# Hybrid layer step: windowed attention, chunk mixing, gated linear attention, projections

A Trainium2 kernel in Tile, and a series of changes to it. Each change is traced through the code, then its result is given.

The kernel takes a 2048-token prompt and eight sample rows through three branches A, B and C and a final output projection. Each slice of `w_in` is loaded, measured by `sq`, given a scale by `sq2`, and scaled and cut into two fp16 halves by `split`, and TensorE then multiplies it by the prompt in three passes. The Python code emits units in a fixed order, and `tick` advances a model clock that pops deferred steps from the time-sorted list `EV`, so preparation and attention steps are traced in among the units. On-chip tiles come from tagged pools with few buffers, such as `slot`, `yy`, `pha` and the PSUM tags `pp` and `mx`. Tile orders instructions by the data they share and by the release of those buffers, so a value must be written earlier in the trace than it is read.

## The inputs

The reference program's inputs, by name, type and shape:

~~~text
x_prompt: float32 [1, 2048, 1024]
x_sample: float32 [8, 1, 1024]
state_swa_k: float32 [1, 8, 128, 2, 64]
state_swa_v: float32 [1, 8, 128, 2, 64]
state_gla: float32 [1, 8, 4, 64, 128]
rel_bias: float32 [32, 8]
norm_g: float32 [1, 1024]
w_in: float32 [1, 1024, 4368]
sinks: float32 [1, 8]
spatial_w: float32 [1, 8, 128, 128]
spatial_b: float32 [1, 8, 128]
chunk_ln_g: float32 [1, 512]
chunk_ln_b: float32 [1, 512]
gla_w_up: float32 [1, 16, 256]
gla_b_up: float32 [1, 256]
gla_norm_g: float32 [1, 512]
w_out: float32 [1, 1536, 1024]
final_norm_g: float32 [1024]
~~~

## The kernel

This version passes the check below. Parts that the changes do not touch are left out, as marked.

~~~python
import bisect
import math
from contextlib import ExitStack
import concourse.bass as bass
import concourse.tile as tile
from concourse import mybir
from concourse._compat import with_exitstack
from concourse.masks import make_identity
F32 = mybir.dt.float32
F16 = mybir.dt.float16
BF16 = mybir.dt.bfloat16
I32 = mybir.dt.int32
U32 = mybir.dt.uint32
AF = mybir.ActivationFunctionType
ALU = mybir.AluOpType
AX = mybir.AxisListType
PSUM = bass.MemoryType.PSUM
DRAM = bass.MemoryType.DRAM
SEQ = 2048
NB = 8
DM = 1024
DMIX = 1536
EPS = 1e-6
NCH = 8
CT = SEQ // NCH
NTILE = SEQ // 128
QS = 2.0 ** -15
PBIAS = 14.0 * math.log(2.0)
ETAB = 384
OFF = {}
# ... lines 31 to 35 left out
DIN = _o
@with_exitstack
def hybrid_step_kernel(ctx: ExitStack, tc: tile.TileContext, I, O):
    nc = tc.nc
    V, S, G, PE, SP = nc.vector, nc.scalar, nc.gpsimd, nc.tensor, nc.sync
    cst = ctx.enter_context(tc.tile_pool(name="cst", bufs=1))
    sm = ctx.enter_context(tc.tile_pool(name="sm", bufs=4))
    hp_ = ctx.enter_context(tc.tile_pool(name="hT", bufs=8))
    sl_ = ctx.enter_context(tc.tile_pool(name="slot", bufs=4))
    one = ctx.enter_context(tc.tile_pool(name="one", bufs=1))
    wk = ctx.enter_context(tc.tile_pool(name="wk", bufs=2))
    psp = ctx.enter_context(tc.tile_pool(name="psp", bufs=4, space=PSUM))
    psm = ctx.enter_context(tc.tile_pool(name="psm", bufs=4, space=PSUM))
    dr = ctx.enter_context(tc.tile_pool(name="dr", bufs=1, space=DRAM))
    cnt = [0]
    ONE = ("sinkc", "selc", "sw0", "sla", "slx", "sqd", "ski", "spr")
    TWO = ()
    VTB = 7
    FLD = 2.0
    MA0, MAD, MAS, MAP = 17, 6.5, 2.5, 21
    HT0, HTD, HTL = 22, 11, 18
    WB = {"pha": 1, "phb": 1, "yy": 6}
# ... lines 58 to 60 left out
    def small(shape, dt=F32, tag=None):
        w = 1
        for d in shape[1:]:
            w *= d
        return sm.tile(shape, dt, tag=tag or f"sm{w}", name=nm("sm"), bufs=1 if tag in ONE else 2 if tag in TWO else 8 if w <= 16 else 4)
    def pbank():
        return psp.tile([128, 512], F32, tag="pp", name=nm("pp"))
    def mbank():
        return psm.tile([128, 512], F32, tag="mx", name=nm("mx"))
    def hbuf(shape, dt):
        return hp_.tile(shape, dt, tag="hT", name=nm("hb"))
    def slot(shape, dt):
        return sl_.tile(shape, dt, tag="slot", name=nm("sl"))
    def w4(tag, shape, dt=F32):
        return wk.tile(shape, dt, tag=tag, name=nm(tag), bufs=WB.get(tag, 2))
    y_d = dr.tile([SEQ + NB, DMIX], F32, name="y_d")
    e_d = dr.tile([8, ETAB], F32, name="e_d")
    hs_d = dr.tile([16, DM], F16, name="hs_d")
    ys_d = dr.tile([16, DMIX], F16, name="ys_d")
    sp_d = dr.tile([NB, DIN], F32, name="sp_d")
    w_in = I["w_in"][0]
    w_out = I["w_out"][0]
    xp = I["x_prompt"][0]
    xs = I["x_sample"].rearrange("b t d -> (b t) d")
    ident = cst.tile([128, 128], F32, name="ident")
    ones = cst.tile([128, 128], F32, name="ones")
    upm = cst.tile([128, 128], F32, name="upm")
    gcol = cst.tile([128, 8], F32, name="gcol")
    gmax2 = cst.tile([128, 1], F32, name="gmax2")
    sinkb = cst.tile([128, 8], F32, name="sinkb")
    hs = cst.tile([128, 8, 32], F16, name="hs")
    selg = cst.tile([128, 8], F32, name="selg")
    LR = cst.tile([128, NTILE, 16], F32, name="LR")
    invs = cst.tile([128, 16], F32, name="invs")
    scal = cst.tile([128, 16], F32, name="scal")
    bup = cst.tile([128, 2], F32, name="bup")
    CHB = {1: 10, 2: 3, 4: 4}
    def chain(p, n):
        t = sm.tile([p, 8 * n], F32, tag=f"ch{n}", name=nm("ch"), bufs=CHB[n])
        return [t[:, i * n:(i + 1) * n] for i in range(8)]
    def rsqrt(ch, n):
        v, vh, y, b = ch[0], ch[1], ch[2], ch[3]
        V.tensor_scalar(out=vh, in0=v, scalar1=-0.5, scalar2=None, op0=ALU.mult)
        V.tensor_scalar(out=y.bitcast(I32), in0=v.bitcast(I32), scalar1=1, scalar2=None, op0=ALU.logical_shift_right)
        V.tensor_scalar(out=y.bitcast(I32), in0=y.bitcast(I32), scalar1=-1.0, scalar2=float(0x5F3759DF),
                        op0=ALU.mult, op1=ALU.add)
# ... lines 107 to 114 left out
    def pow2_scale(ch, base_inv, s_out, inv_out):
        T, e = ch[0].bitcast(I32), ch[1].bitcast(I32)
        V.tensor_scalar(out=e, in0=T, scalar1=24, scalar2=None, op0=ALU.logical_shift_right)
        si, ii = ch[2].bitcast(I32), ch[3].bitcast(I32)
        V.tensor_scalar(out=si, in0=e, scalar1=-1.0, scalar2=205.0, op0=ALU.mult, op1=ALU.add)
        V.tensor_scalar(out=ii, in0=e, scalar1=1.0, scalar2=float(base_inv), op0=ALU.mult, op1=ALU.add)
        V.tensor_scalar(out=s_out.bitcast(I32), in0=si, scalar1=23, scalar2=None, op0=ALU.logical_shift_left)
        V.tensor_scalar(out=inv_out.bitcast(I32), in0=ii, scalar1=23, scalar2=None, op0=ALU.logical_shift_left)
    SL = {}
    LOADP = {}
    INVI = {}
    def prep_slice(name, idx, cols, stage, dst, nload=1):
        n = sum(w for _, w in cols)
        inv = invs[:, idx:idx + 1]
        INVI[name] = inv
        st = {}
        def load_part(a, b):
            if "sg" not in st:
                st["sg"] = stage()
            for ap, k0, k1 in st["sg"]:
                lo, hi = max(a, k0), min(b, k1)
                c = 0
                for off, w in cols:
                    if lo < hi:
                        SP.dma_start(out=ap[:, lo - k0:hi - k0, c:c + w],
                                     in_=w_in[lo * 128:hi * 128, off:off + w].rearrange("(k p) n -> p k n", p=128))
                    c += w
        def load():
            for a in range(0, 8, 2):
                load_part(a, a + 2)
        def sq():
            st["dst"] = dst()
            SL[name] = st["dst"]
            acc = small([128, 4])
            for ap, k0, k1 in st["sg"]:
                for k in range(k0, k1, 2):
                    jk = st["dst"][:, 0, k:k + 2, :].bitcast(BF16)
                    S.activation(out=jk, in_=ap[:, k - k0:k - k0 + 2], func=AF.Square, accum_out=acc[:, k // 2:k // 2 + 1])
            st["acc"] = acc
        def sq2():
            acc = st["acc"]
            ps = mbank()
            tc.keep_in_program_order(PE.matmul(ps[:, 0:4], ones, acc, start=True, stop=True))
            ch = chain(128, 1)
            V.tensor_reduce(out=ch[5], in_=ps[:, 0:4], axis=AX.X, op=ALU.add)
            V.tensor_scalar(out=ch[0], in0=ch[5], scalar1=gmax2, scalar2=2e-20, op0=ALU.mult, op1=ALU.max)
            s = ch[4]
            pow2_scale(ch, 39, s, inv)
            gs = sm.tile([128, 8], F32, tag="gs", name=nm("gs"), bufs=3)
            V.tensor_scalar(out=gs, in0=gcol, scalar1=s, scalar2=None, op0=ALU.mult)
            st["gs"] = gs
        def split(a, b):
            def f():
                for ap, k0, k1 in st["sg"]:
                    for k in range(max(a, k0), min(b, k1)):
                        src = ap[:, k - k0, :]
                        hi = st["dst"][:, 0, k, :]
                        lo = st["dst"][:, 1, k, :]
                        gk = st["gs"][:, k:k + 1]
                        S.activation(out=hi, in_=src, func=AF.Copy, scale=gk)
                        V.scalar_tensor_tensor(out=lo, in0=src, scalar=gk, in1=hi, op0=ALU.mult, op1=ALU.subtract)
            return f
        LOADP[name] = [(lambda a=a: load_part(a, a + 2)) for a in range(0, 8, 2)]
        return [load, sq, sq2, split(0, 4), split(4, 8)]
    def stage_h(n):
        def f():
            return [(hbuf([128, 4, n], F32), 0, 4), (hbuf([128, 4, n], F32), 4, 8)]
        return f
    def stage_slot(n):
        def f():
            return [(slot([128, 8, n], F32), 0, 8)]
        return f
    def dst_slot(n):
        return lambda: slot([128, 2, 8, n], F16)
    def dst_one(n):
        return lambda: one.tile([128, 2, 8, n], F16, tag="s1", name=nm("s1"))
# ... lines 191 to 194 left out
    def x_bufs(j):
        if not xst:
            xst[0], xst[1] = slot([128, 4096], F32), slot([128, 4096], F32)
        b = xst[j // 2][:, (j % 2) * 2048:(j % 2 + 1) * 2048]
# ... lines 199 to 218 left out
    def hs_prep():
# ... lines 220 to 225 left out
        h16 = sm.tile([128, 8, 16], F16, tag="h16", name="h16", bufs=1)
# ... lines 227 to 231 left out
    EV = []
    def at(t, *fs):
        for f in fs:
            cnt[0] += 1
            bisect.insort(EV, (t, cnt[0], f))
    def tick(cols):
        now[0] += cols / 2400.0
        while EV and EV[0][0] <= now[0]:
            EV.pop(0)[2]()
    COST = {"unit_va": 24 * 144, "unit_k": 24 * CT, "unit_q": 24 * CT, "unit_qkc": 24 * CT, "unit_f": 36 * 512}
    PASSES = ((0, 0), (0, 1), (1, 0))
# ... lines 243 to 263 left out
    scolA = cst.tile([128, 4, 8], F32, name="scolA")
    scolC = cst.tile([128, 4, 8], F32, name="scolC")
    slr = cst.tile([16, 8], F32, name="slr")
    def four_way(ps, n, lhs, ws):
        for i, w in enumerate(ws):
            g = 32 * (i % 4)
            PE.matmul(ps[g:g + 32, :n], lhs(i), w, start=(i < 4), stop=(i >= len(ws) - 4))
    def sample_proj(name, n, outs, keep=None):
        w = SL[name]
        inv = INVI[name]
        m = n % 128
        ps = mbank()
        four_way(ps, min(n, 512), lambda i: hs[:, i // 2, :], [w[:, i % 2, i // 2, 0:n] for i in range(16)])
        part = w4("yy", [128, 512])
        S.activation(out=part[:, :n], in_=ps[:, :n], func=AF.Copy, scale=inv)
        if keep is not None or m:
            p2 = mbank()
            cols = range(n // 128) if keep is not None else ()
            for ct in cols:
                PE.matmul(p2[:, ct * 8:ct * 8 + 8], part[:, ct * 128:(ct + 1) * 128], selg, start=True, stop=True)
            if keep is not None:
                V.tensor_copy(out=keep.rearrange("p a b -> p (a b)"), in_=p2[:, 0:32])
            if m:
                PE.matmul(p2[:m, 32:40], part[:, n - m:n], selg, start=True, stop=True)
                V.tensor_copy(out=slr, in_=p2[:m, 32:40])
        if outs:
            p3 = mbank()
            nf = n - m
            PE.matmul(p3[:8, :nf], selg, part[:, :nf], start=True, stop=True)
            row = w4("yy", [8, 512])
            S.copy(row[:, :nf], p3[:8, :nf])
            for a, b, off in outs:
                SP.dma_start(out=sp_d[:, off:off + b - a], in_=row[:, a:b])
    BM = {}
    def startup_consts():
        G.memset(ones, 1.0)
        make_identity(nc, ident)
        SP.dma_start(out=gcol, in_=I["norm_g"][0].rearrange("(k p) -> p k", p=128))
        gm = small([128, 1])
        V.tensor_reduce(out=gm, in_=gcol, axis=AX.X, op=ALU.max, apply_absolute_value=True)
        ps = mbank()
        PE.matmul(ps[:1, 0:128], gm, ident, start=True, stop=True)
        m1 = small([1, 1])
        V.tensor_reduce(out=m1, in_=ps[:1, 0:128], axis=AX.X, op=ALU.max)
        ps2 = mbank()
        PE.matmul(ps2[:, 0:1], ones[0:1, :], m1, start=True, stop=True)
        g1 = small([128, 1])
        V.tensor_copy(out=g1, in_=ps2[:, 0:1])
        V.scalar_tensor_tensor(out=gmax2, in0=g1, scalar=2.0, in1=g1, op0=ALU.mult, op1=ALU.mult)
    lc = {}
    def lc_load():
        SP.dma_start(out=upm, in_=I["c_up"])
        SP.dma_start(out=sinkb, in_=bass.AP(tensor=I["sinks"].tensor, offset=0, ap=[[0, 128], [1, 8]]))
        SP.dma_start(out=bup, in_=I["gla_b_up"][0].rearrange("(k p) -> p k", p=128))
        relx = sm.tile([33, 8], F32, tag="relx", name="relx", bufs=1)
        G.memset(relx, 1.0)
        SP.dma_start(out=relx[0:32, :], in_=I["rel_bias"])
        oh = w4("yy", [33, ETAB])
        SP.dma_start(out=oh, in_=I["c_oh"])
        lc["fl"] = small([128, 128])
        SP.dma_start(out=lc["fl"], in_=I["c_flip"])
        lc["relx"], lc["oh"] = relx, oh
    def lc_bias():
        ps = mbank()
        PE.matmul(ps[:8, :ETAB], lc["relx"], lc["oh"], start=True, stop=True)
        et = w4("yy", [8, ETAB])
        V.tensor_copy(out=et, in_=ps[:8, :ETAB])
        SP.dma_start(out=e_d, in_=et)
        BM["t"] = one.tile([128, 8, 256], F32, tag="bm", name="BM")
        for half in range(2):
            lc[half] = w4("Lp", [128, 4, 256])
            SP.dma_start(out=lc[half], in_=bass.AP(tensor=e_d.tensor, offset=half * 4 * ETAB,
                                                   ap=[[1, 128], [ETAB, 4], [1, 256]]))
    def lc_bm(half):
        def f():
            for q in range(2):
                ps = mbank()
                PE.matmul(ps, lc["fl"], lc[half][:, 2 * q:2 * q + 2, :].rearrange("p a b -> p (a b)"),
                          start=True, stop=True)
                V.tensor_scalar(out=BM["t"][:, half * 4 + 2 * q:half * 4 + 2 * q + 2, :].rearrange("p a b -> p (a b)"),
                                in0=ps, scalar1=rS, scalar2=-3e38, op0=ALU.mult, op1=ALU.max)
# ... lines 345 to 348 left out
    hgA = scal[:, 2:3]
    cB = scal[:, 3:4]
    hgB = scal[:, 4:5]
    cq = scal[:, 5:6]
    hgC = scal[:, 6:7]
    def consts_A0():
        V.tensor_scalar(out=cS, in0=INVI["A0"], scalar1=INVI["A1"], scalar2=0.125 / (QS * QS), op0=ALU.mult, op1=ALU.mult)
        V.reciprocal(out=rS, in_=cS)
    def consts_A():
        V.tensor_scalar(out=hgA, in0=INVI["A2"], scalar1=0.5, scalar2=None, op0=ALU.mult)
        V.tensor_scalar(out=cA, in0=hgA, scalar1=INVI["A1"], scalar2=1.0 / QS, op0=ALU.mult, op1=ALU.mult)
    Qt, Kt, Vt, Gt = {}, {}, {}, {}
    def unit_k(c):
        def f():
# ... lines 363 to 368 left out
                src = ps[kv * 64:kv * 64 + 64, :CT]
                own = slice(kv * 64, kv * 64 + 64)
                oth = slice(64 - kv * 64, 128 - kv * 64)
                hi, lo = kt[:, 2 * kv, 128:], kt[:, 2 * kv + 1, 128:]
                S.activation(out=hi[own], in_=src, func=AF.Copy, scale=QS)
                S.activation(out=hi[oth], in_=src, func=AF.Copy, scale=QS)
                V.scalar_tensor_tensor(out=lo[own], in0=src, scalar=QS, in1=hi[own], op0=ALU.mult, op1=ALU.subtract)
                V.scalar_tensor_tensor(out=lo[oth], in0=src, scalar=QS, in1=hi[own], op0=ALU.mult, op1=ALU.subtract)
            if c == NCH - 1:
                kf = small([128, 128])
                V.tensor_scalar(out=kf, in0=ps[:, CT - 128:CT], scalar1=INVI["A1"], scalar2=None, op0=ALU.mult)
                p2 = mbank()
                PE.transpose(p2[:, 0:128], kf, ident)
                ko = small([128, 128])
                S.copy(ko, p2[:, 0:128])
                SP.dma_start(out=O["swa_k_prompt"][0, 0].rearrange("s k d -> s (k d)"), in_=ko)
        return f
    def unit_va(c, j):
        def f():
            t = 2 * c + j
            ps = mm_tok("A1", 128, 144, c, j)
            vt = sm.tile([128, 2, 2, 64], F16, tag="vt", name=nm("vt"), bufs=VTB)
            Vt[t] = vt
            pv = ps[:, 0:128].rearrange("p (a b) -> p a b", a=2)
            S.activation(out=vt[:, :, 0, :], in_=pv, func=AF.Copy, scale=QS)
            V.scalar_tensor_tensor(out=vt[:, :, 1, :], in0=pv, scalar=QS, in1=vt[:, :, 0, :],
                                   op0=ALU.mult, op1=ALU.subtract)
            V.tensor_scalar(out=LR[:, t, :], in0=ps[:, 128:144], scalar1=INVI["A1"], scalar2=None, op0=ALU.mult)
            if t == NTILE - 1:
                vo = small([128, 128])
                V.tensor_scalar(out=vo, in0=ps[:, 0:128], scalar1=INVI["A1"], scalar2=None, op0=ALU.mult)
                SP.dma_start(out=O["swa_v_prompt"][0, 0].rearrange("s k d -> s (k d)"), in_=vo)
        return f
    def unit_q(c, i):
        def f():
            ps = mm_col("A0", i * 128, 128, c)
            if i == 0:
                Qt[c] = w4("qk", [128, 4, 2, CT], F16)
            qt = Qt[c]
            for par in range(2):
                src = ps[par * 64:par * 64 + 64, :CT]
                own = slice(par * 64, par * 64 + 64)
                oth = slice(64 - par * 64, 128 - par * 64)
                S.activation(out=qt[own, i, par, :], in_=src, func=AF.Copy, scale=QS)
                V.scalar_tensor_tensor(out=qt[oth, i, par, :], in0=src, scalar=QS, in1=qt[own, i, par, :],
                                       op0=ALU.mult, op1=ALU.subtract)
        return f
    def unit_gate(name, hg, c, j):
        def f():
            ps = mm_tok(name, 0, 512, c, j)
            g = w4("yy", [128, 512])
            Gt[2 * c + j] = g
            S.activation(out=g, in_=ps, func=AF.Tanh, scale=hg)
            V.scalar_tensor_tensor(out=g, in0=g, scalar=1.0, in1=ps, op0=ALU.add, op1=ALU.mult)
        return f
    ast = {}
    def a_scores(n, hb):
        def f():
            c, j = divmod(n, 2)
            W = 256 if n else 128
            ko = j * 128 + (256 - W)
            L = w4("Lp", [128, 4, W])
            mx = small([128, 4])
            ast[n, hb] = {"L": L, "mx": mx}
            for pr in range(2):
                ps = mbank()
                pv = ps[:, :2 * W].rearrange("p (a b) -> p a b", a=2)
                for hh in range(2):
                    h = 4 * hb + 2 * pr + hh
                    for hl in range(2):
                        PE.matmul(pv[:, hh, :], Qt[c][:, h // 2, h % 2, j * 128:(j + 1) * 128],
                                  Kt[c][:, 2 * hb + hl, ko:ko + W], start=(hl == 0), stop=(hl == 1))
                for hh in range(2):
                    i = 2 * pr + hh
                    V.tensor_tensor_reduce(out=L[:, i, :], in0=pv[:, hh, :], in1=BM["t"][:, 4 * hb + i, 256 - W:256],
                                           scale=cS, scalar=-3e38, op0=ALU.add, op1=ALU.max,
                                           accum_out=mx[:, i:i + 1])
        return f
    def a_soft(n, hb):
        def f():
            L = ast[n, hb]["L"]
            sk = sinkb[:, 4 * hb:4 * hb + 4]
            m2 = small([128, 4])
            V.tensor_tensor(out=m2, in0=ast[n, hb]["mx"], in1=sk, op=ALU.max)
            nb = small([128, 4])
            V.tensor_scalar(out=nb, in0=m2, scalar1=-1.0, scalar2=PBIAS, op0=ALU.mult, op1=ALU.add)
            sd = small([128, 4])
            V.tensor_tensor(out=sd, in0=sk, in1=nb, op=ALU.add)
            den = small([128, 4])
            es = small([128, 4])
            S.activation(out=es, in_=sd, func=AF.Exp)
            ast[n, hb]["nb"] = nb
            ast[n, hb]["den"] = den
            ast[n, hb]["es"] = es
        return f
    def a_exp(n, hb, q):
        def f():
            st = ast[n, hb]
            L, nb, den = st["L"], st["nb"], st["den"]
            for i in (2 * q, 2 * q + 1):
                S.activation(out=L[:, i, :], in_=L[:, i, :], func=AF.Exp, bias=nb[:, i:i + 1],
                             accum_out=den[:, i:i + 1])
        return f
    def a_split(n, hb):
        def f():
            st = ast[n, hb]
            L = st["L"]
            W = 256 if n else 128
            P = [w4("pha", [128, 4, W], F16), w4("phb", [128, 4, W], F16)]
# ... lines 478 to 481 left out
            if hb == 0:
                rc = sm.tile([128, 8], F32, tag="rc", name=nm("rc"), bufs=3)
# ... lines 484 to 489 left out
            PT = w4("pt", [128, 2, nt, 128], F16)
# ... lines 491 to 494 left out
    def a_pv(n, hb):
        def f():
            c, j = divmod(n, 2)
            ns = 2 if n else 1
            ps = mbank()
            PT = ast[n, hb]["PT"]
            for hh in range(4):
# ... lines 502 to 508 left out
            if hb == 0:
                ast[n, "y"] = w4("yy", [128, 8, 64])
            y = ast[n, "y"][:, 4 * hb:4 * hb + 4, :]
            V.tensor_tensor(out=y, in0=ps[:, 0:256].rearrange("p (a b) -> p a b", a=4),
# ... lines 513 to 517 left out
        return f
    wsT = {}
    def consts_B():
        t = one.tile([128, 2048], F32, tag="bm", name="phB")
        wsT["w"] = t[:, 0:1024].rearrange("p (a b) -> p a b", a=8)
        wsT["g"] = t[:, 1024:1536]
        wsT["b"] = t[:, 1536:2048]
        wsT["bs"] = sm.tile([128, 8], F32, tag="bs", name="bs", bufs=1)
        ws = [w4("pha", [128, 4, 128]), w4("phb", [128, 4, 128])]
        for q in range(2):
            SP.dma_start(out=ws[q], in_=I["spatial_w"][0, 4 * q:4 * q + 4].rearrange("h i j -> i h j"))
        SP.dma_start(out=wsT["g"], in_=I["chunk_ln_g"].partition_broadcast(128).rearrange("p a b -> p (a b)"))
        SP.dma_start(out=wsT["b"], in_=I["chunk_ln_b"].partition_broadcast(128).rearrange("p a b -> p (a b)"))
        bsr = small([8, 128])
        SP.dma_start(out=bsr, in_=I["spatial_b"][0])
        for q in range(2):
            ps = mbank()
            for i in range(4):
                PE.transpose(ps[:, i * 128:(i + 1) * 128], ws[q][:, i, :], ident)
            V.tensor_tensor(out=wsT["w"][:, 4 * q:4 * q + 4, :], in0=ps.rearrange("p (a b) -> p a b", a=4),
                            in1=upm.unsqueeze(1).to_broadcast([128, 4, 128]), op=ALU.mult)
        ps = mbank()
        PE.transpose(ps[:, 0:8], bsr, ident[:8, :8])
        V.tensor_copy(out=wsT["bs"], in_=ps[:, 0:8])
    vf = {}
    def unit_vb(c, j):
        def f():
            ps = mm_tok("B0", 0, 512, c, j)
            if j == 0:
                vf[c] = w4("kk", [128, 2, 512])
            S.activation(out=vf[c][:, j, :], in_=ps, func=AF.Copy, scale=INVI["B0"])
        return f
    def unit_ub(c, j):
        def f():
            ps = mm_tok("B2", 0, 512, c, j)
            g = Gt[2 * c + j]
            V.tensor_tensor(out=g, in0=ps, in1=g, op=ALU.mult)
        return f
    def ln_stats(src, p, nt):
# ... lines 557 to 561 left out
        ch = chain(p, nt)
        V.tensor_scalar(out=ch[0], in0=mv[:, :, 1], scalar1=EPS, scalar2=None, op0=ALU.add)
        r = rsqrt(ch, nt)
        nmr = ch[4]
# ... lines 566 to 568 left out
        def f():
            r, nmr = ln_stats(vf[c], 128, 2)
            for j in range(2):
                S.activation(out=vf[c][:, j, :], in_=vf[c][:, j, :], func=AF.Identity, scale=r[:, j:j + 1],
                             bias=nmr[:, j:j + 1])
        return f
    def b_aff(c):
        def f():
            for j in range(2):
                V.tensor_tensor(out=vf[c][:, j, :], in0=vf[c][:, j, :], in1=wsT["g"], op=ALU.mult)
                V.tensor_tensor(out=vf[c][:, j, :], in0=vf[c][:, j, :], in1=wsT["b"], op=ALU.add)
# ... lines 580 to 601 left out
    def mixB(c):
        return [[b_ln(c)], [b_aff(c)], [], [b_mix(c, 0)], [b_mix(c, 1)]]
    gl = {}
    bh = {}
    Bm = cst.tile([128, 2, 16], F32, name="Bm")
    Bl = cst.tile([128, 2, 16], F32, name="Bl")
    Fs = cst.tile([128, 2, 16], F32, name="Fs")
    c0 = {}
    wup = []
    def load_wup():
        for hp in range(2):
            t = sm.tile([16, 128], F32, tag="vt", name=nm("wup"), bufs=VTB)
# ... lines 614 to 623 left out
        wst = sm.tile([96, 256], BF16, tag="vt", name="wst", bufs=VTB)
# ... lines 625 to 627 left out
        idb = sm.tile([128, 128], BF16, tag="vt", name="idb", bufs=VTB)
# ... lines 629 to 658 left out
        def f():
            for hp in range(2):
                S.activation(out=c0[g][:, hp, :], in_=bh[g][hp], func=AF.Abs)
            S.activation(out=c0[g], in_=c0[g], func=AF.Exp, scale=-1.0)
        return f
    def c0_ln(gs):
        def f():
            for g in gs:
                S.activation(out=c0[g], in_=c0[g], func=AF.Ln, bias=1.0)
        return f
    def c0_scan(g):
        def f():
            for hp in range(2):
                V.scalar_tensor_tensor(out=c0[g][:, hp, :], in0=bh[g][hp], scalar=0.0, in1=c0[g][:, hp, :],
                                       op0=ALU.min, op1=ALU.subtract)
                for i in range(4):
                    bs_ = slice(i * 128, i * 128 + 128)
                    V.tensor_tensor_scan(out=bh[g][hp][:, bs_], data0=ones, data1=c0[g][:, hp, bs_], initial=0.0,
                                         op0=ALU.mult, op1=ALU.add)
                b3 = bh[g][hp].rearrange("p (n t) -> p n t", t=128)
                V.tensor_copy(out=Bm[:, hp, 4 * g:4 * g + 4], in_=b3[:, :, 63])
                V.tensor_copy(out=Bl[:, hp, 4 * g:4 * g + 4], in_=b3[:, :, 127])
                V.tensor_tensor(out=b3, in0=b3,
                                in1=Bm[:, hp, 4 * g:4 * g + 4].unsqueeze(2).to_broadcast([128, 4, 128]), op=ALU.subtract)
        return f
    def alloc_C():
        s1f = one.tile([128, 2176], F32, tag="s1", name="s1c")
# ... lines 686 to 689 left out
    def consts_C():
        t = one.tile([128, 2048], F32, tag="bm", name="phC")
# ... lines 692 to 701 left out
        def f():
            e = w4("kk", [128, 2, 2, CT])
            Et[c] = e
            g, j = divmod(c, 2)
            for hp in range(2):
                src = bh[g][hp][:, j * CT:(j + 1) * CT]
                S.activation(out=e[:, 0, hp], in_=src, func=AF.Exp, scale=1.0 / 16.0)
                S.activation(out=e[:, 1, hp], in_=src, func=AF.Exp, scale=-1.0 / 16.0)
        return f
    def unit_qkc(c, w, hp):
        def f():
            ps = mm_col("C0", w * 256 + hp * 128, 128, c)
            if w == 0 and hp == 0:
                QKc[c] = w4("qk", [128, 2, 2, CT])
            V.scalar_tensor_tensor(out=QKc[c][:, w, hp, :], in0=ps[:, :CT], scalar=cq if w == 0 else INVI["C0"],
                                   in1=Et[c][:, w, hp, :], op0=ALU.mult, op1=ALU.mult)
        return f
    def unit_vc(c, j):
        def f():
            ps = mm_tok("C1", 0, 512, c, j)
            if j == 0:
                vC[c] = w4("Lp", [128, 2, 512])
            S.activation(out=vC[c][:, j, :], in_=ps, func=AF.Copy, scale=INVI["C1"])
# ... lines 725 to 727 left out
        def f():
            base()
            V.tensor_tensor(out=Gt[2 * c + j], in0=Gt[2 * c + j], in1=gl["gn"], op=ALU.mult)
        return f
    def c_kT(c):
        def f():
            kt = w4("yy", [128, 2, 256])
            gl["kT"] = [kt[:, 0, :], kt[:, 1, :]]
            for j in range(2):
                ps = mbank()
                for hp in range(2):
                    PE.transpose(ps[:, hp * 128:(hp + 1) * 128], QKc[c][:, 1, hp, j * 128:(j + 1) * 128], ident)
                S.copy(gl["kT"][j], ps[:, 0:256])
        return f
    def c_att(c, j):
        def f():
            sl = slice(j * 128, (j + 1) * 128)
            att = gl["att"][j]
            for par in range(2):
                rows = slice(par * 64, par * 64 + 64)
                ps = mbank()
                pv = ps[:, 0:256].rearrange("p (a b) -> p a b", a=2)
                for hp in range(2):
                    PE.matmul(pv[:, hp, :], QKc[c][rows, 1, hp, sl], QKc[c][rows, 0, hp, sl], start=True, stop=True)
                V.copy_predicated(out=att.rearrange("p (a b) c -> p b a c", b=2)[:, par],
                                  mask=upm.bitcast(U32).unsqueeze(1).to_broadcast([128, 2, 128]), data=pv)
# ... lines 754 to 815 left out
    wos = cst.tile([128, 2], F32, name="wos")
    fin = {}
    def wo_sum(i):
        def f():
            st = slot([128, 4, DM], F32)
            SP.dma_start(out=st, in_=w_out[i * 512:(i + 1) * 512, :].rearrange("(k p) n -> p k n", p=128))
            if i == 0:
                fin["acc"] = sm.tile([128, 3], F32, tag="woacc", name="woacc", bufs=1)
            S.activation(out=st, in_=st, func=AF.Square, accum_out=fin["acc"][:, i:i + 1])
            if i == 2:
                ps = mbank()
                PE.matmul(ps[:, 0:3], ones, fin["acc"], start=True, stop=True)
                ch = chain(128, 1)
                V.tensor_reduce(out=ch[4], in_=ps[:, 0:3], axis=AX.X, op=ALU.add)
                V.tensor_scalar(out=ch[0], in0=ch[4], scalar1=2.0, scalar2=2e-30, op0=ALU.mult, op1=ALU.max)
                pow2_scale(ch, 49, wos[:, 0:1], wos[:, 1:2])
        return f
    def wo_load(i):
        def f():
            st = slot([128, 4, DM], F32)
            fin["st", i] = st
            SP.dma_start(out=st, in_=w_out[i * 512:(i + 1) * 512, :].rearrange("(k p) n -> p k n", p=128))
        return f
    def wo_split(i, q):
        def f():
            st = fin["st", i]
            w = hbuf([128, 2, 2, DM], F16)
            wo[2 * i + q] = w
            src = st[:, 2 * q:2 * q + 2, :]
            S.activation(out=w[:, 0], in_=src, func=AF.Copy, scale=wos[:, 0:1])
            V.scalar_tensor_tensor(out=w[:, 1], in0=src, scalar=wos[:, 0:1], in1=w[:, 0], op0=ALU.mult, op1=ALU.subtract)
# ... lines 847 to 850 left out
    FT = {}
    def f_load(t):
        def f():
            F = slot([128, 4096], F32)
            FT[t] = {"y": F[:, 0:1536], "x": F[:, 1536:2560],
                     "h": F[:, 2560:4096].bitcast(F16).rearrange("p (a b) -> p a b", a=2)}
            SP.dma_start(out=FT[t]["y"], in_=y_d[t * 128:(t + 1) * 128, :])
            SP.dma_start(out=FT[t]["x"], in_=xp[t * 128:(t + 1) * 128, :])
# ... lines 859 to 869 left out
    def f_prep(t):
        def f():
            d = FT[t]
            d["inv"] = sm.tile([128, 1], F32, tag="finv", name=nm("finv"), bufs=4)
            y_split(d, 128, d["inv"])
            yT = hbuf([128, 2, 12, 128], F16)
            d["yT"] = yT
            for hl in range(2):
                SP.dma_start_transpose(out=yT[:, hl], in_=d["h"][:, hl, :])
# ... lines 879 to 918 left out
    sa = {}
    def sA_load():
        kp, vp = w4("pt", [128, 8, 128]), w4("pt", [128, 8, 128])
        sa["K"], sa["V"] = kp, vp
# ... lines 923 to 942 left out
        SP.dma_start(out=sel, in_=I["c_sel"])
    def sA_kT():
        kt = [w4("pha", [128, 4, 128]), w4("phb", [128, 4, 128])]
        sa["KT"] = kt
# ... lines 947 to 960 left out
    def sA_soft():
# ... lines 962 to 965 left out
        L = small([64, 128])
# ... lines 967 to 979 left out
        P = small([64, 128])
# ... lines 981 to 1028 left out
    def sC_la():
        ea = cst.tile([128, 2, 8], F32, name="sea")
# ... lines 1031 to 1043 left out
    def sC_exp():
# ... lines 1045 to 1047 left out
        ei = cst.tile([128, 2, 8], F32, name="sei")
        S.activation(out=ei, in_=l, func=AF.Exp, scale=-1.0 / 16.0)
        sc["ei"] = ei
    def sC_load():
        sc["S"], sc["v"] = hbuf([128, 8, 2, 128], F32), hbuf([128, 8, 2, 128], F32)
        for e in range(2):
# ... lines 1054 to 1118 left out
    def sF_prep():
        F = slot([128, 4096], F32)
# ... lines 1121 to 1125 left out
        d["inv"] = sm.tile([NB, 1], F32, tag="sfinv", name="sfinv", bufs=1)
# ... lines 1127 to 1129 left out
        yT = sm.tile([128, 12, 16], F16, tag="ysT", name="ysT", bufs=1)
        SP.dma_start_transpose(out=yT, in_=ys_d)
        d["yT"] = sm.tile([128, 12, 32], F16, tag="ysP", name="ysP", bufs=1)
        G.memset(d["yT"], 0.0)
        G.tensor_copy(out=d["yT"][:, :, 0:16], in_=yT)
    def sF_unit():
# ... lines 1136 to 1147 left out
        final_norm(d["x"], O["y_sample"].rearrange("b t d -> (b t) d"), d["y"][:, 0:1024], NB)
    def weave(units, side):
        total = sum(COST.get(u.__qualname__.split(".")[2], 24 * 512) for u in units) / 2400.0
        for i, fs in enumerate(side):
            at(now[0] + (i + 1) * total / len(side) - 1e-3, *fs)
        for u in units:
            u()
    def merge(*seqs):
        n = max((len(s) for s in seqs), default=0)
        out = [[] for _ in range(n)]
        for s in seqs:
            for i, fs in enumerate(s):
                out[i * n // len(s)] += fs
        return out
    def spread(steps, at, total):
        out = [[] for _ in range(total)]
        for s, i in zip(steps, at):
            out[min(i, total - 1)].append(s)
        return out
    if True:
# ... lines 1168 to 1193 left out
        prC = [prep_slice(f"C{i}", 6 + i, [(OFF[n], 512)], stage_slot(512), dst_slot(512))
               for i, n in enumerate(("qc", "vc", "gc"))]
        def hp_steps(c):
            if c >= NCH:
                return []
            a, b = 2 * c, 2 * c + 1
            nx = [(lambda t=t: x_load(t)) for t in (a + 4, b + 4) if t < NTILE]
            return [[lambda: h_tile(a)], nx[:1], [], [lambda: h_tile(b)], nx[1:]]
        def unitsA(c):
            return [unit_va(c, 0), unit_va(c, 1), unit_k(c)] + [unit_q(c, i) for i in range(4)]
        def gatesA(c):
            return [unit_gate("A2", hgA, c, 0), unit_gate("A2", hgA, c, 1)]
        TQ, TG, TC = 15.68, 20.48, 25.92
        tg = [TQ * 2 + 5.12 * (n + 1) for n in range(4)]
        for n in range(4, NTILE):
            tg.append(2 * TQ + TG + TC * (n // 2 - 2) + TQ + 5.12 * (n % 2 + 1))
        TB = tg[-1]
        for m in range(32):
# ... lines 1212 to 1217 left out
            at(max(t0 + MAP, tg[n] + 0.5 + hb), a_pv(n, hb))
        at(1.0, lambda: h_tile(2))
        at(2.0, lc_bias)
        at(3.0, lambda: h_tile(3))
        at(7.0, lc_bm(0))
        at(9.0, lc_bm(1))
        for t in range(4, NTILE):
            at(HT0 + HTD * (t - 4) - HTL, lambda t=t: x_load(t))
            at(HT0 + HTD * (t - 4), lambda t=t: h_tile(t))
        at(HT0 + HTD * 12, hs_prep)
        at(11.0, prA2[1])
        at(14.0, prA2[2], prA2[3])
        at(18.0, prA2[4], consts_A)
        tb = HT0 + HTD * 12 + 4
        for f, d in zip(LOADP["B0"] + prB[0][1:], (0, 3, 6, 9, 12, 20, 21.5, 24)):
            at(tb + d, f)
        tb += 24
        for i, f in enumerate(LOADP["B1"]):
            at(tb + 3 * i, f)
        tb = TB - 12
        for f, d in zip(prB[1][1:], (0, 8, 9.5, 11)):
            at(tb + d, f)
        ts = 2 * TQ + TG + 4 * TC + 18
        at(ts, lambda: sample_proj("A1", 272, [(0, 256, OFF["ka"])]))
        at(ts + 8, lambda: sample_proj("A0", 512, [], keep=scolA))
        at(ts + 16, lambda: sample_proj("A2", 512, [(0, 512, OFF["ga"])]))
        at(TB - 3, prB[2][0])
        for u in unitsA(0) + unitsA(1) + gatesA(0) + gatesA(1):
            u()
        for c in range(2, NCH):
            for u in unitsA(c) + gatesA(c):
                u()
        for c in range(NCH):
            units = [unit_vb(c, 0), unit_vb(c, 1), unit_gate("B1", hgB, c, 0), unit_gate("B1", hgB, c, 1),
                     unit_ub(c, 0), unit_ub(c, 1)]
            extra = []
            if c == 0:
                for f, d in zip(prB[2][1:], (0, 9, 10.5, 12)):
                    at(now[0] + d, f)
                V.tensor_scalar(out=hgB, in0=INVI["B1"], scalar1=0.5, scalar2=None, op0=ALU.mult)
                side = [[]] * 11 + [[lambda: V.tensor_scalar(out=cB, in0=hgB, scalar1=INVI["B2"], scalar2=None, op0=ALU.mult),
                                     consts_B]]
            else:
                side = mixB(c - 1)
            if c == 1:
                extra = spread([sA_load, sA_kT], [1, 4], 6)
            if c == 2:
                extra = spread([sA_soft, sA_pv,
                                lambda: sample_proj("B0", 512, [(0, 512, OFF["vb"])]),
                                lambda: sample_proj("B1", 512, [(0, 512, OFF["gb"])]),
                                lambda: sample_proj("B2", 512, [(0, 512, OFF["ub"])])], [0, 2, 3, 4, 5], 6)
            if c == 3:
                extra = spread([sB], [2], 6)
            if c == 4:
                extra = spread([load_wup, alloc_C, c0_up(0), c0_up(1), c0_exp(0), c0_exp(1), c0_ln((0, 1)), c0_scan(0), c0_scan(1)],
                               [0, 0, 0, 1, 2, 3, 4, 5, 5], 6)
            if c == 5:
                extra = spread([c0_up(2), c0_up(3), c0_exp(2), c0_exp(3), sC_la, c0_ln((2, 3)), sC_ln, c0_scan(2),
                                c0_scan(3), sC_exp],
                               [0, 1, 2, 2, 3, 4, 4, 5, 5, 5], 6)
            if c == 6:
                extra = spread([prC[0][0]], [3], 6)
            if c == 7:
                extra = spread(prC[0][1:] + [prC[1][0]], [1, 2, 3, 4, 4], 6)
            weave(units, merge(side, extra) or [[]])
        for c in range(NCH):
            if c == 0:
# ... lines 1285 to 1289 left out
            units = [unit_qkc(c, 0, 0), unit_qkc(c, 0, 1), unit_qkc(c, 1, 0), unit_qkc(c, 1, 1),
                     unit_vc(c, 0), unit_vc(c, 1), unit_gc(c, 0), unit_gc(c, 1)]
            side = []
            extra = []
            if c == 0:
                def hgc():
                    V.tensor_scalar(out=hgC, in0=INVI["C2"], scalar1=0.5, scalar2=None, op0=ALU.mult)
                extra = spread(prC[1][1:] + prC[2][0:3] + [hgc] + prC[2][3:], [0, 0, 0, 1, 1, 3, 3, 3, 4, 4], 8)
            else:
                side = mixC(c - 1)
            if c + 1 < NCH:
                extra = merge(extra, spread([c_exp(c + 1)], [7], 8))
            if c == 1:
                extra = merge(extra, spread([
                    lambda: sample_proj("C0", 512, [], keep=scolC),
                    lambda: sample_proj("C1", 512, [(0, 512, OFF["vc"])]),
                    lambda: sample_proj("C2", 512, [(0, 512, OFF["gc"])])], [1, 4, 6], 8))
            if c == 2:
                extra = merge(extra, spread([sC_load], [0], 8))
            if c == 3:
                extra = merge(extra, spread([sC_mix, sC_state], [0, 2], 8))
            if c in (1, 2, 3):
                extra = merge(extra, spread([wo_sum(c - 1)], [3], 8))
            if c in (4, 5, 6):
                i = c - 4
                extra = merge(extra, spread([wo_load(i), wo_split(i, 0), wo_split(i, 1)], [0, 5, 6], 8))
            if c == 7:
                extra = merge(extra, spread([f_load(0), f_prep(0), f_load(1)], [0, 3, 6], 8))
            weave(units, merge(side, extra) or [[]])
        side = mixC(NCH - 1)
        fin_consts()
        for t in range(NTILE):
            if t + 1 < NTILE and t:
                f_prep(t + 1)()
            if t + 2 < NTILE:
                at(now[0] + FLD, f_load(t + 2))
            ex = []
            if t == 0:
                ex = side + [[f_prep(1)]]
            if t == 2:
                ex = [[sF_prep]]
            if t == 4:
                ex = [[sF_unit]]
            weave([unit_f(t, 0), unit_f(t, 1)], ex or [[]])
_INS = ['x_prompt', 'x_sample', 'state_swa_k', 'state_swa_v', 'state_gla', 'rel_bias', 'norm_g', 'w_in', 'sinks',
        'spatial_w', 'spatial_b', 'chunk_ln_g', 'chunk_ln_b', 'gla_w_up', 'gla_b_up', 'gla_norm_g', 'w_out',
        'final_norm_g']
_OUTS = [('y_prompt', (1, 2048, 1024)), ('y_sample', (8, 1, 1024)), ('swa_k_prompt', (1, 1, 128, 2, 64)),
# ... lines 1338 to 1340 left out
def _consts():
    import numpy as np
    n = np.arange(ETAB)
    dist = 255 - n
# ... lines 1345 to 1352 left out
    oh[32, ~ok] = -1e30
    up = np.triu(np.ones((128, 128), np.float32))
    flip = np.ascontiguousarray(np.eye(128, dtype=np.float32)[::-1])
    sel = np.zeros((64, 2), np.float32)
# ... lines 1357 to 1360 left out
def kernel(**inputs):
    import numpy as np
    import concourse.bacc as bacc
    from concourse.bass_utils import run_bass_kernel_spmd
    nc = bacc.Bacc("TRN2", target_bir_lowering=False, num_devices=1)
    arrays, I, O = {}, {}, {}
    src = {name: np.ascontiguousarray(inputs[name]) for name in _INS}
    src.update(_consts())
    for name, a in src.items():
        arrays[f"in_{name}_dram"] = a
        I[name] = nc.dram_tensor(f"in_{name}_dram", a.shape, mybir.dt.from_np(a.dtype), kind="ExternalInput").ap()
    for i, (name, shape) in enumerate(_OUTS):
        O[name] = nc.dram_tensor(f"out_{i}_dram", shape, F32, kind="ExternalOutput").ap()
    with tile.TileContext(nc) as tc:
        hybrid_step_kernel(tc, I, O)
    r = run_bass_kernel_spmd(nc, [arrays], core_ids=[0])
    return tuple(r.results[0][f"out_{i}_dram"] for i in range(len(_OUTS)))
~~~

## The check

Each version is built for the chip and then run in the instruction-level simulator with its race detector on. The run must end, and the outputs must be finite and agree with the reference within bounds. A version can fail by a data race (a PSUM bank conflict among them), a semaphore race, a deadlock, NaN or inf, wrong values, a read of memory that it has not written, or a refusal by the build. The simulator fills memory that was never written with NaN and refuses most reads of bytes that still belong to an earlier tile. Tile gives a tile its slot at its first write; tiles of one tag take their slots in the order in which the code first writes them, while other ready work may be reordered; a deadlock over slots is found when the kernel is built.

## Change 1, to the kernel above

This one passes the check and is taken as given; some later changes start from it.

~~~diff
--- before.py
+++ after.py
@@ -78,6 +78,7 @@
     hs_d = dr.tile([16, DM], F16, name="hs_d")
     ys_d = dr.tile([16, DMIX], F16, name="ys_d")
     sp_d = dr.tile([NB, DIN], F32, name="sp_d")
+    sq_d = dr.tile([DIN // 16 + 8, 128 * 16], F32, name="sq_d")
     w_in = I["w_in"][0]
     w_out = I["w_out"][0]
     xp = I["x_prompt"][0]
@@ -276,24 +277,34 @@
         four_way(ps, min(n, 512), lambda i: hs[:, i // 2, :], [w[:, i % 2, i // 2, 0:n] for i in range(16)])
         part = w4("yy", [128, 512])
         S.activation(out=part[:, :n], in_=ps[:, :n], func=AF.Copy, scale=inv)
-        if keep is not None or m:
+        def columns():
             p2 = mbank()
             cols = range(n // 128) if keep is not None else ()
-            for ct in cols:
-                PE.matmul(p2[:, ct * 8:ct * 8 + 8], part[:, ct * 128:(ct + 1) * 128], selg, start=True, stop=True)
+            todo = [(p2[:, ct * 8:ct * 8 + 8], part[:, ct * 128:(ct + 1) * 128]) for ct in cols]
+            if m:
+                todo.append((p2[:m, 32:40], part[:, n - m:n]))
+            for o, a in todo:
+                tc.keep_in_program_order(PE.matmul(o, a, selg, start=True, stop=True))
             if keep is not None:
                 V.tensor_copy(out=keep.rearrange("p a b -> p (a b)"), in_=p2[:, 0:32])
             if m:
-                PE.matmul(p2[:m, 32:40], part[:, n - m:n], selg, start=True, stop=True)
                 V.tensor_copy(out=slr, in_=p2[:m, 32:40])
+        if keep is not None or m:
+            at(now[0] + 6, columns)
         if outs:
-            p3 = mbank()
-            nf = n - m
-            PE.matmul(p3[:8, :nf], selg, part[:, :nf], start=True, stop=True)
-            row = w4("yy", [8, 512])
-            S.copy(row[:, :nf], p3[:8, :nf])
-            for a, b, off in outs:
-                SP.dma_start(out=sp_d[:, off:off + b - a], in_=row[:, a:b])
+            (a, nf, off), = outs
+            nb = nf // 64
+            base = off * 128
+            SP.dma_start(out=bass.AP(tensor=sq_d.tensor, offset=base, ap=[[nf, 128], [1, nf]]), in_=part[:, :nf])
+            t = w4("yy", [8 * nb, 8, 64])
+            for g in range(4):
+                SP.dma_start(out=t[:, 2 * g:2 * g + 2, :],
+                             in_=bass.AP(tensor=sq_d.tensor, offset=base + 32 * g * nf, ap=[[64, 8 * nb], [8 * nf, 2], [1, 64]]))
+            red = small([8 * nb, 64])
+            def add():
+                V.tensor_reduce(out=red, in_=t.rearrange("p q j -> p j q"), axis=AX.X, op=ALU.add)
+                SP.dma_start(out=bass.AP(tensor=sp_d.tensor, offset=off, ap=[[DIN, 8], [64, nb], [1, 64]]), in_=red)
+            at(now[0] + 8, add)
     BM = {}
     def startup_consts():
         G.memset(ones, 1.0)
@@ -375,13 +386,15 @@
                 V.scalar_tensor_tensor(out=lo[own], in0=src, scalar=QS, in1=hi[own], op0=ALU.mult, op1=ALU.subtract)
                 V.scalar_tensor_tensor(out=lo[oth], in0=src, scalar=QS, in1=hi[own], op0=ALU.mult, op1=ALU.subtract)
             if c == NCH - 1:
-                kf = small([128, 128])
+                kf = sm.tile([128, 128], F32, tag="kf", name="kf", bufs=1)
                 V.tensor_scalar(out=kf, in0=ps[:, CT - 128:CT], scalar1=INVI["A1"], scalar2=None, op0=ALU.mult)
-                p2 = mbank()
-                PE.transpose(p2[:, 0:128], kf, ident)
-                ko = small([128, 128])
-                S.copy(ko, p2[:, 0:128])
-                SP.dma_start(out=O["swa_k_prompt"][0, 0].rearrange("s k d -> s (k d)"), in_=ko)
+                def turn():
+                    p2 = mbank()
+                    tc.keep_in_program_order(PE.transpose(p2[:, 0:128], kf, ident))
+                    ko = small([128, 128])
+                    S.copy(ko, p2[:, 0:128])
+                    SP.dma_start(out=O["swa_k_prompt"][0, 0].rearrange("s k d -> s (k d)"), in_=ko)
+                at(now[0] + 8, turn)
         return f
     def unit_va(c, j):
         def f():
@@ -530,6 +543,9 @@
         SP.dma_start(out=wsT["b"], in_=I["chunk_ln_b"].partition_broadcast(128).rearrange("p a b -> p (a b)"))
         bsr = small([8, 128])
         SP.dma_start(out=bsr, in_=I["spatial_b"][0])
+        wsT["ws"], wsT["bsr"] = ws, bsr
+    def consts_B2():
+        ws, bsr = wsT["ws"], wsT["bsr"]
         for q in range(2):
             ps = mbank()
             for i in range(4):
@@ -1260,7 +1276,7 @@
             else:
                 side = mixB(c - 1)
             if c == 1:
-                extra = spread([sA_load, sA_kT], [1, 4], 6)
+                extra = spread([consts_B2, sA_load, sA_kT], [0, 1, 4], 6)
             if c == 2:
                 extra = spread([sA_soft, sA_pv,
                                 lambda: sample_proj("B0", 512, [(0, 512, OFF["vb"])]),
@@ -1305,7 +1321,7 @@
                     lambda: sample_proj("C1", 512, [(0, 512, OFF["vc"])]),
                     lambda: sample_proj("C2", 512, [(0, 512, OFF["gc"])])], [1, 4, 6], 8))
             if c == 2:
-                extra = merge(extra, spread([sC_load], [0], 8))
+                extra = merge(extra, spread([sC_load], [1], 8))
             if c == 3:
                 extra = merge(extra, spread([sC_mix, sC_state], [0, 2], 8))
             if c in (1, 2, 3):
~~~

## Change 2, on top of change 1

~~~diff
--- before.py
+++ after.py
@@ -386,15 +386,13 @@
                 V.scalar_tensor_tensor(out=lo[own], in0=src, scalar=QS, in1=hi[own], op0=ALU.mult, op1=ALU.subtract)
                 V.scalar_tensor_tensor(out=lo[oth], in0=src, scalar=QS, in1=hi[own], op0=ALU.mult, op1=ALU.subtract)
             if c == NCH - 1:
-                kf = sm.tile([128, 128], F32, tag="kf", name="kf", bufs=1)
+                kf = small([128, 128])
                 V.tensor_scalar(out=kf, in0=ps[:, CT - 128:CT], scalar1=INVI["A1"], scalar2=None, op0=ALU.mult)
-                def turn():
-                    p2 = mbank()
-                    tc.keep_in_program_order(PE.transpose(p2[:, 0:128], kf, ident))
-                    ko = small([128, 128])
-                    S.copy(ko, p2[:, 0:128])
-                    SP.dma_start(out=O["swa_k_prompt"][0, 0].rearrange("s k d -> s (k d)"), in_=ko)
-                at(now[0] + 8, turn)
+                p2 = mbank()
+                PE.transpose(p2[:, 0:128], kf, ident)
+                ko = small([128, 128])
+                S.copy(ko, p2[:, 0:128])
+                SP.dma_start(out=O["swa_k_prompt"][0, 0].rearrange("s k d -> s (k d)"), in_=ko)
         return f
     def unit_va(c, j):
         def f():
@@ -1251,8 +1249,9 @@
         for i, f in enumerate(LOADP["B1"]):
             at(tb + 3 * i, f)
         tb = TB - 12
-        for f, d in zip(prB[1][1:], (0, 8, 9.5, 11)):
+        for f, d in zip(prB[1][1:], (0, 12, 13.5, 15)):
             at(tb + d, f)
+        at(tb + 12.2, lambda: V.tensor_scalar(out=hgB, in0=INVI["B1"], scalar1=0.5, scalar2=None, op0=ALU.mult))
         ts = 2 * TQ + TG + 4 * TC + 18
         at(ts, lambda: sample_proj("A1", 272, [(0, 256, OFF["ka"])]))
         at(ts + 8, lambda: sample_proj("A0", 512, [], keep=scolA))
@@ -1268,9 +1267,8 @@
                      unit_ub(c, 0), unit_ub(c, 1)]
             extra = []
             if c == 0:
-                for f, d in zip(prB[2][1:], (0, 9, 10.5, 12)):
+                for f, d in zip(prB[2][1:], (0, 12, 13.5, 15)):
                     at(now[0] + d, f)
-                V.tensor_scalar(out=hgB, in0=INVI["B1"], scalar1=0.5, scalar2=None, op0=ALU.mult)
                 side = [[]] * 11 + [[lambda: V.tensor_scalar(out=cB, in0=hgB, scalar1=INVI["B2"], scalar2=None, op0=ALU.mult),
                                      consts_B]]
             else:
~~~

The change puts the last key transpose back inside `unit_k`, delays the B1 and B2 steps, and replaces the `hgB` multiply of the `c == 0` block by one at `tb + 12.2`. Two things are to be checked: whether `hgB` is written after B1's `sq2` and before `unit_gate` and `cB` read it, and whether B2's splits are traced before `unit_ub` reads the slice.

With `tb = TB - 12`, B1's `sq2` is due at `TB`, the new multiply at `TB + 0.2` and the splits at `TB + 1.5` and `TB + 3`. `at` inserts by time and `tick` pops the earliest entry, so `inv` of B1 is traced as written before the multiply reads it. The direct multiply at the head of the `c == 0` block is deleted, so no read of `INVI["B1"]` stands there any more. The costs of the A units add up to 2 * `TQ` + `TG` + 6 * `TC` = 207.36, which is `TB`, so the block starts there. `unit_gate("B1", hgB, c, 0)` is the third unit, starting 2 * 5.12 = 10.24 into the block, and `cB` comes 30.719 into it. Both follow the write.

B2's load is due at `TB - 3`; if it has to wait for a buffer that B1's splits still read, that wait ends, because those splits read only B1's own tiles. Its `sq2` and splits are due at 12, 13.5 and 15, and the splits cover `k` 0 to 3 and 4 to 7. `unit_ub(c, 0)` is the fifth unit and starts at 20.48, so it reads a complete slice.

In `unit_k`, `kf` and `ko` take two of the four `sm128` buffers and `p2` one `mx` bank. The copy empties `p2` and the DMA empties `ko`.

Verdict: it passes the check.

Result: the version passed the check.

## Change 3, on top of change 1

~~~diff
--- before.py
+++ after.py
@@ -1268,9 +1268,8 @@
                      unit_ub(c, 0), unit_ub(c, 1)]
             extra = []
             if c == 0:
-                for f, d in zip(prB[2][1:], (0, 9, 10.5, 12)):
+                for f, d in zip(prB[2][1:], (0, 12, 13.5, 15)):
                     at(now[0] + d, f)
-                V.tensor_scalar(out=hgB, in0=INVI["B1"], scalar1=0.5, scalar2=None, op0=ALU.mult)
                 side = [[]] * 11 + [[lambda: V.tensor_scalar(out=cB, in0=hgB, scalar1=INVI["B2"], scalar2=None, op0=ALU.mult),
                                      consts_B]]
             else:
~~~

The change moves B2's `sq2` and its two splits to 12, 13.5 and 15 after the start of `c == 0`, and removes the `hgB` multiply from that block. Two things are to be checked: whether some instruction still writes `hgB` before `unit_gate("B1", hgB, ...)` and `cB` read it, and whether B2's splits are traced before `unit_ub` reads the slice.

`hgB` is `scal[:, 4:5]`, a column of a tile in the `cst` pool. The deleted line `V.tensor_scalar(out=hgB, in0=INVI["B1"], scalar1=0.5, scalar2=None, op0=ALU.mult)` is what fills that column. B1's `sq2` still runs at `TB - 4`, but its result goes to `invs`. `consts_A` writes `hgA`, column 2, and `hgc` writes `hgC`, column 6, so neither reaches column 4.

The units of `c == 0` run in list order. The third, `unit_gate("B1", hgB, c, 0)`, issues `S.activation(out=g, in_=ps, func=AF.Tanh, scale=hg)` with `hg` pointing at column 4, in the span from 10.24 to 15.36 of the block. That is the first read of bytes never written. `cB`, in the side step at 30.719, would read the same column later.

B2's splits are due at 13.5 and 15, while `unit_ub(c, 0)`, the fifth unit, starts at 4 * 5.12 = 20.48, so that place holds. A chip would scale the gate by whatever the column happened to contain, so the harm is real.

Verdict: it reads memory that it has not written, or goes out of bounds.

Result: the version read memory that it had not written, or went out of bounds.

~~~text
RuntimeError: Attempt to read data for sbuf tensor scal_97 (id: 16) accessed memory that's uninitialized
~~~

## Change 4, to the kernel above

~~~diff
--- before.py
+++ after.py
@@ -1252,9 +1252,8 @@
                      unit_ub(c, 0), unit_ub(c, 1)]
             extra = []
             if c == 0:
-                for f, d in zip(prB[2][1:], (0, 9, 10.5, 12)):
+                for f, d in zip(prB[2][1:], (0, 12, 13.5, 15)):
                     at(now[0] + d, f)
-                V.tensor_scalar(out=hgB, in0=INVI["B1"], scalar1=0.5, scalar2=None, op0=ALU.mult)
                 side = [[]] * 11 + [[lambda: V.tensor_scalar(out=cB, in0=hgB, scalar1=INVI["B2"], scalar2=None, op0=ALU.mult),
                                      consts_B]]
             else:
~~~

The change deletes the `hgB` multiply in the `c == 0` block and sets B2's `sq2` and splits to 12, 13.5 and 15 after that block starts. Two things are to be checked: whether B2's `sq2` and splits come before `cB` and `unit_ub` use their results, and whether `hgB` is written before `unit_gate("B1", hgB, ...)` and `cB` read it.

The `c == 0` block has six units of 24 * 512 / 2400 = 5.12 each. B2's load is due at `TB - 3`, and its remaining steps fall at 0, 12, 13.5 and 15 from the start of the block. `unit_ub(c, 0)` is the fifth unit and starts at 20.48, behind both splits. `cB` is in the last of twelve side steps, at 30.72 - 0.001, behind the `sq2` that writes `INVI["B2"]`. The later B2 times therefore hold.

`hgB` is `scal[:, 4:5]`. In the kernel above its value comes from the multiply of `INVI["B1"]` by 0.5 at the head of this block, and the diff deletes that line. B1's `sq2` at `TB - 4` still writes its column of `invs`, but the halved copy in `scal` is gone.

The third unit, `unit_gate("B1", hgB, c, 0)`, starts at 10.24 and passes the column as `scale=hg` to its Tanh activation. This reads a part of `scal` that was never written, well before `cB` would read it at 30.719. On a chip the gate would be computed with leftover contents.

Verdict: it reads memory that it has not written, or goes out of bounds.

Result: the version read memory that it had not written, or went out of bounds.

~~~text
RuntimeError: Attempt to read data for sbuf tensor scal_96 (id: 16) accessed memory that's uninitialized
~~~
